# A change to a kernel

A Trainium2 kernel in Tile for eight cores. Each change is traced through the code before it is run; then its result is given, and at the end why.

## The inputs

From the reference program:

~~~python
D_MODEL = 1024
BATCH = 1
SEQ = 256
DEPTH = 1
MEM_LEN = 256
D_RNN = D_MODEL
LRU_HEADS = 16
LRU_HEAD_DIM = D_RNN // LRU_HEADS
LRU_CONV = 4
LRU_C = 8.0
D_CONV = D_MODEL
CONF_KERNEL = 31
N_BRANCH = 2
D_IN = 2 * D_RNN + 2 * D_CONV + N_BRANCH * D_MODEL
XA_HEADS = 4
XA_HEAD_DIM = D_MODEL // XA_HEADS
N_EXPERTS = 32
TOP_K = 4
D_EXPERT = D_MODEL
SWIGLU_ALPHA = 1.702
SWIGLU_LIMIT = 7.0
MOE_BLOCK = 256
NORM_EPS = 1e-5
kernel_name = "hybrid_rglru_conformer_xattn_moe_encoder"
~~~

The reference program's inputs, by name, type and shape, before any split over the cores:

~~~text
x: bfloat16 [1, 256, 1024]
mem: bfloat16 [1, 256, 1024]
norm_mix_g: bfloat16 [1, 1024]
w_in: bfloat16 [1, 1024, 6144]
b_branch_gate: bfloat16 [1, 2, 1024]
lru_conv_w: bfloat16 [1, 4, 1024]
lru_conv_b: bfloat16 [1, 1024]
lru_w_a: bfloat16 [1, 2, 16, 64, 64]
lru_b_a: bfloat16 [1, 2, 1024]
lru_w_i: bfloat16 [1, 2, 16, 64, 64]
lru_b_i: bfloat16 [1, 2, 1024]
lru_lambda: bfloat16 [1, 2, 1024]
w_rnn_out: bfloat16 [1, 1024, 1024]
conf_dw_w: bfloat16 [1, 31, 1024]
conf_dw_b: bfloat16 [1, 1024]
conf_ln_g: bfloat16 [1, 1024]
conf_ln_b: bfloat16 [1, 1024]
w_conf_out: bfloat16 [1, 1024, 1024]
w_out: bfloat16 [1, 1024, 1024]
norm_xa_g: bfloat16 [1, 1024]
norm_mem_g: bfloat16 [1, 1024]
xa_w_q: bfloat16 [1, 1024, 1024]
xa_w_kv: bfloat16 [1, 1024, 2048]
xa_w_o: bfloat16 [1, 1024, 1024]
norm_ffn_g: bfloat16 [1, 1024]
router_w: bfloat16 [1, 1024, 32]
router_b: bfloat16 [1, 32]
exp_w_up: bfloat16 [1, 32, 1024, 2048]
exp_b_up: bfloat16 [1, 32, 2048]
exp_w_down: bfloat16 [1, 32, 1024, 1024]
exp_b_down: bfloat16 [1, 32, 1024]
final_norm_g: bfloat16 [1024]
~~~

## The kernel

This version passes the check below. Parts that the changes do not touch are left out, as marked.

~~~python
import concourse.bass as bass
from concourse import mybir
BF = mybir.dt.bfloat16
F32 = mybir.dt.float32
I32 = mybir.dt.int32
AF = mybir.ActivationFunctionType
ALU = mybir.AluOpType
AX = mybir.AxisListType
ALL = ("core_a", "core_b", "hbm")
RG = [list(range(8))]
EPS = 1e-5
DEBUG = ""
NRING = 6
SLOT = 4096
NTMP = 10
CAP = 64
def input_shard_spec():
    col = (None, None, ALL)
    return {
        "b_branch_gate": col,
        "lru_conv_w": col,
        "lru_conv_b": (None, ALL),
        "lru_w_a": (None, None, ALL, None, None),
        "lru_b_a": col,
        "lru_w_i": (None, None, ALL, None, None),
        "lru_b_i": col,
        "lru_lambda": col,
        "w_rnn_out": col,
        "conf_dw_w": col,
        "conf_dw_b": (None, ALL),
        "conf_ln_g": (None, ALL),
        "conf_ln_b": (None, ALL),
        "w_conf_out": col,
        "w_out": col,
        "norm_xa_g": (None, ALL),
        "xa_w_q": (None, None, ("core_a", "core_b")),
        "xa_w_o": col,
        "norm_ffn_g": (None, ALL),
        "router_w": (None, ALL, None),
        "exp_w_up": (None, ALL, None, None),
        "exp_b_up": (None, ALL, None),
        "exp_w_down": (None, ALL, None, None),
        "exp_b_down": (None, ALL, None),
        "final_norm_g": (ALL,),
    }
def kernel(tc, ins, outs):
    nc = tc.nc
    V, S, G, T = nc.vector, nc.scalar, nc.gpsimd, nc.tensor
    out = outs[0]
    def dep(a, b):
        tc.add_manual_dep(
            a.ins, b.ins.name,
            mybir.DependencyInfo(mybir.DependencyClass.Sync, mybir.DependencyReason.DATA),
            reason="bounded load queue")
    with tc.sbuf_pool(name="cst", bufs=1) as cp, tc.sbuf_pool(name="tmp", bufs=NTMP) as tp, tc.sbuf_pool(name="big", bufs=1) as bp:
        names = [0]
        def sb(shape, dt=F32, pool=cp):
            names[0] += 1
            return pool.tile(shape, dt, name=f"t{names[0]}")
        def tmp(shape, dt=F32):
            return tp.tile(shape, dt, name="tmp")
        def at(off, shape, dt=BF):
            names[0] += 1
            return bp.tile(shape, dt, name=f"b{names[0]}", offset=int(off))
        BX = 0
        M1 = [24832 + i * SLOT for i in range(9)]
        M2 = [24832 + (9 + i) * SLOT for i in range(7)]
        M3 = [24832 + (16 + i) * SLOT for i in range(4)]
        RS = [24832 + (20 + i) * SLOT for i in range(NRING)]
        M4 = [24832 + (20 + NRING + i) * SLOT for i in range(3)]
        st_sb, stg = sb([128, 4]), sb([128, 8, 4])
        yr, yrg = sb([128, 512], BF), at(M3[0], [128, 8, 512])
        sl, slg = [sb([128, 256], BF) for _ in range(2)], [at(M3[2 + a], [128, 8, 256]) for a in range(2)]
        x2p, x2g = [sb([128, 97]) for _ in range(2)], [sb([128, 8, 97]) for _ in range(2)]
        rec = [sb([128, 8, 128], BF) for _ in range(2)]
        x3p, x3g = [sb([128, 65]) for _ in range(2)], [sb([128, 8, 65]) for _ in range(2)]
        mgo, oo = ([sb([128, 256], BF) for _ in range(2)] for _ in range(2))
        x1p = at(BX + 20512, [128, 4, 2, 129], F32)
        ident = sb([128, 128], BF)
        G.memset(ident[:], 0.0)
        G.affine_select(out=ident[:], in_=ident[:], compare_op=ALU.not_equal, fill=1.0, base=0,
                        pattern=[[-1, 128]], channel_multiplier=1)
        mhalf = sb([128, 4])
        V.memset(mhalf[:], -0.5)
        pid = nc.sync.partition_id()
        xt = at(M1[3], [128, 2, 1024])
        nc.sync.dma_start(out=xt[:], in_=ins["x"][0].rearrange("(a p) f -> p a f", p=128))
        R0, R1, R2 = sb([8, 128], BF), sb([50, 128], BF), sb([7, 128], BF)
        row = {}
        n = 0
        for nm, ap, cnt, eng in (
            ("gmix", ins["norm_mix_g"][0].rearrange("(k p) -> k p", p=128), 8, R0),
            ("dw", ins["conf_dw_w"][0], 31, R1),
            ("cw", ins["lru_conv_w"][0], 4, R1), ("cb", ins["lru_conv_b"][:, :], 1, R1),
            ("lam", ins["lru_lambda"][0], 2, R1), ("ba", ins["lru_b_a"][0], 2, R1), ("bi", ins["lru_b_i"][0], 2, R1),
            ("gmem", ins["norm_mem_g"][0].rearrange("(k p) -> k p", p=128), 8, R1),
            ("db", ins["conf_dw_b"][:, :], 1, 0), ("lg", ins["conf_ln_g"][:, :], 1, 0),
            ("lb", ins["conf_ln_b"][:, :], 1, 0), ("bg", ins["b_branch_gate"][0], 2, 0),
            ("gxa", ins["norm_xa_g"][:, :], 1, 0), ("gff", ins["norm_ffn_g"][:, :], 1, 0),
        ):
            n = {"dw": 8, "db": 60}.get(nm, n)
            row[nm] = (n, cnt, ap)
            if eng:
                n0 = n - (0 if eng is R0 else 8)
                (G if nm in ("lam", "ba", "bi", "gmem") else S).dma_start(out=eng[n0:n0 + cnt, :], in_=ap)
            if nm == "cb":
                S.activation(sb([128, 1])[:], mhalf[:, 0:1], AF.Tanh)
            n += cnt
        def small(*nms):
            for nm in nms:
                n, c, ap = row[nm]
                nc.sync.dma_start(out=R2[n - 60:n - 60 + c, :], in_=ap)
        wbd = at(M1[6] + 8960, [128, 4, 128])
        G.memset(wbd[:], 0.0)
        def gatew(gi, nm):
            for h in range(2):
                nc.sync.dma_start(
                    out=wbd[h * 64:(h + 1) * 64, gi:gi + 2, h * 64:(h + 1) * 64],
                    in_=ins[nm][0, :, h].rearrange("z i j -> i z j"))
        wi = at(M1[0], [128, 6, 8, 128])
        wv_in = ins["w_in"][0].rearrange("(k p) (s f) -> p s k f", p=128, s=6)
        def load_wi(s):
            nc.sync.dma_start(out=wi[:, s], in_=wv_in[:, s, :, bass.ds(pid * 128, 128)])
# ... lines 124 to 136 left out
        def colw(nm, off, rows="(p k) f -> p k f"):
            t = at(off, [128, 8, 128])
            nc.sync.dma_start(out=t[:], in_=ins[nm][0].rearrange(rows, p=128))
            return t
        rw, rbr, fgr, bup, bdn = sb([128, 32], BF), sb([1, 32], BF), sb([1, 128], BF), sb([64, 128], BF), sb([4, 1024], BF)
# ... lines 142 to 154 left out
        wo = colw("xa_w_o", M2[4] + 2048, "(k p) f -> p k f")
        order = RS + [M1[3], M1[1], M1[6], M1[7], M1[8], M1[0], M2[0], M1[2], M1[4], M1[5]] + M3 + [M2[3], M2[5], M2[6], M2[1], M2[2]] + M4 + [M2[4]]
        sched = [("u", 0), ("u", 1), ("d", 0), ("u", 2), ("d", 1), ("u", 3), ("d", 2), ("d", 3)]
        bank = {"u": [[] for _ in range(4)], "d": [[] for _ in range(4)]}
        srcs = []
        for kind, e in sched:
            for k in range(8 if kind == "u" else 4):
                if kind == "u":
                    src = ins["exp_w_up"][0, e, k * 128:(k + 1) * 128, :]
                    srcs.append((kind, e, [src[:, 0:1024], src[:, 1024:2048]]))
                else:
                    src = ins["exp_w_down"][0, e, k * 256:(k + 1) * 256, :]
                    srcs.append((kind, e, [src[0:128, :], src[128:256, :]]))
        done, freed = [0], [0]
        def halves_to(n_, ins_=None):
            while done[0] < min(n_, 2 * len(srcs)):
                i, h = divmod(done[0], 2)
                kind, e, src = srcs[i]
                if h == 0:
                    bank[kind][e].append(at(order[i % len(order)], [128, 2, 1024]))
                d = nc.sync.dma_start(out=bank[kind][e][-1][:, h], in_=src[h])
                if ins_ is not None:
                    dep(d, ins_)
                done[0] += 1
        def burst(n_, ins_=None):
            halves_to(min(done[0] + n_, 2 * len(order)), ins_)
        def used():
            freed[0] += 1
            halves_to(2 * (freed[0] + len(order)))
        burst(14)
        identf = sb([128, 128])
        V.tensor_copy(identf[:], ident[:])
        tri = sb([128, 128], BF)
        G.memset(tri[:], 1.0)
        G.affine_select(out=tri[:], in_=tri[:], compare_op=ALU.is_ge, fill=0.0, base=0,
                        pattern=[[1, 128]], channel_multiplier=-1)
        io_i = sb([128, CAP], I32)
        G.iota(io_i[:], pattern=[[1, CAP]], base=1, channel_multiplier=0)
        onesb = sb([128, 128], BF)
        V.memset(onesb[:], 1.0)
        onesf = sb([128, 128])
        V.memset(onesf[:], 1.0)
        iot = sb([128, CAP], BF)
        V.tensor_copy(iot[:], io_i[:])
        vpad = sb([128, 2, 286], BF)
        V.memset(vpad[:], 0.0)
        xpad = sb([128, 2, 259], BF)
        V.memset(xpad[:], 0.0)
        mg, og = ([at(M + a * SLOT, [128, 8, 256]) for a in range(2)] for M in (BX, BX + 8192))
        x1g = at(BX + 16384, [128, 8, 129], F32)
        cc_cm = tc.collective(replica_groups=RG, sems=15,
                              shared_outs=[t[:] for t in (stg, yrg, *slg, *mg, x1g, *og, *x2g, *rec, *x3g)])
        cc = cc_cm.__enter__()
        sem = list(cc.sems)
        H = [slice(a * 128, (a + 1) * 128) for a in range(2)]
        def split(dst, src):
            S.copy(dst[:, 0], src)
            return V.tensor_tensor(dst[:, 1], src, dst[:, 0], op=ALU.subtract)
        DEAL = "R (j k) f -> S (R j) k f"
        def gather(dst, src, pattern="R p f -> S p R f"):
            s = sem.pop()
            dst = dst[:]
            inc = cc.remote_dma_broadcast_einops(dst, src[:], remote_sem=s, repeat=pattern, sizes={"k": 8} if pattern is DEAL else None)
            cc.wait_inc(s, inc, acquire=[dst])
        def pow_m05(dst, src, n_):
            G.tensor_tensor(dst, src, mhalf[:, 0:n_], op=ALU.pow)
        def rstd_of(ss, n_=2):
            t = sb([128, n_])
            r = sb([128, n_])
            V.tensor_scalar(t[:], ss, 1.0 / 1024, EPS, op0=ALU.mult, op1=ALU.add)
            pow_m05(r[:], t[:], n_)
            return r
        fin_dbg = []
        psU_cm = tc.psum_pool(name="psU", bufs=1)
# ... lines 229 to 231 left out
        def ps(shape, dt=F32):
            return pp.tile(shape, dt, name="ps")
        def mm(o, l, r, i, n_):
            T.matmul(o, l, r, start=(i == 0), stop=(i == n_ - 1))
        wrm = sb([128, 512], BF)
        V.memset(wrm[:], 0.0)
        pw = ps([128, 512])
        vec = sb([128, 96])
        def rows(R, n, lo):
            p = ps([128, n], BF)
            T.transpose(p[:], R[:], ident[0:n, 0:n])
            V.tensor_copy(vec[:, lo:lo + n], p[:])
        def vc(nm, i=0, w=1):
            return vec[:, row[nm][0] + i:row[nm][0] + i + w]
        hvec = sb([128, 96])
        def hv(nm, i=0, w=1):
            return hvec[:, row[nm][0] + i:row[nm][0] + i + w]
# ... lines 249 to 252 left out
        def prep_vectors():
            V.tensor_scalar(hident[:], ident[:], 0.5, None, op0=ALU.mult)
            V.tensor_copy(vecb[:, 0:58], vec[:, 0:58])
            V.tensor_scalar(hvec[:, 0:58], vec[:, 0:58], 0.5, None, op0=ALU.mult)
            d0 = row["dw"][0] + 16
            G.tensor_tensor(dg[:, 16:31], hident[:].unsqueeze(1).to_broadcast([128, 15, 128]),
                            vecb[:, d0:d0 + 15].unsqueeze(2).to_broadcast([128, 15, 128]), op=ALU.mult)
        def taps(js):
            for j in js:
                V.tensor_scalar(dg[:, j], hident[:], vc("dw", j), None, op0=ALU.mult)
        def taps4():
            V.tensor_tensor(dg[:, 31:35], identf[:].unsqueeze(1).to_broadcast([128, 4, 128]),
                            vc("cw", 0, 4).unsqueeze(2).to_broadcast([128, 4, 128]), op=ALU.mult)
# ... lines 266 to 284 left out
        def prep_rows():
            pb = ps([128, 160])
            T.matmul(pb[:, 0:32], onesb[0:1, :], rbr[:], start=True, stop=True)
            T.matmul(pb[:, 32:160], onesb[0:1, :], fgr[:], start=True, stop=True)
            V.tensor_copy(bro[:], pb[:])
            V.tensor_copy(rwf[:], rw[:])
        def norm_stats(src):
            ss = sb([128, 2])
            junk, jv = tmp([128, 1024], BF), tmp([128, 1024], BF)
            V.tensor_tensor_reduce(out=jv[:], in0=src[:, 1], in1=src[:, 1], scale=1.0, scalar=0.0, op0=ALU.mult, op1=ALU.add, accum_out=ss[:, 1:2])
            S.activation(junk[:], src[:, 0], AF.Square, accum_out=ss[:, 0:1])
            return ss
        def norm_T(src, bs):
            pq = {b: ps([128, 2, 256], BF) for b in bs}
            for b in bs:
                for i in range(2):
                    for a in range(2):
                        k = 2 * b + i
                        T.transpose(pq[b][:, i, a * 128:(a + 1) * 128], src[:, a, k * 128:(k + 1) * 128], ident[:])
            return pq
        def norm_split(pq, gname, o):
            for b in pq:
                for i in range(2):
                    S.activation(o[:, 2 * b + i, 0], pq[b][:, i], AF.Copy, scale=vc(gname, 2 * b + i))
                for i in range(2):
                    kk = 2 * b + i
                    V.scalar_tensor_tensor(o[:, kk, 1], pq[b][:, i], vc(gname, kk), o[:, kk, 0], op0=ALU.mult, op1=ALU.subtract)
        def bcast_rows(cols):
            w = cols.shape[1]
            p = ps([128, w * 128])
            for j in range(w):
                T.matmul(p[:, j * 128:(j + 1) * 128], cols[:, j:j + 1].to_broadcast([128, 128]), identf[:], start=True, stop=True)
            return p
        ET = mybir.EngineType
# ... lines 319 to 323 left out
        def warm(n):
            p = pu2.tile([128, 512], F32, name="pu")
            for _ in range(n):
                T.matmul(p[:], wrm[:, 0:128], wrm[:], start=True, stop=True)
# ... lines 328 to 345 left out
        def zacc(p, s, lo=0, hi=16):
            for i in range(lo, hi):
                mm(p[:], wi[:, s, i // 2], hT[:, i // 2, i % 2], i, 16)
        def zout(p):
            o = tmp([128, 256])
            V.tensor_tensor(o[:], p[:], rbc[:], op=ALU.mult)
            return o
# ... lines 353 to 377 left out
        def conv(lo, hi):
            for j in range(lo, hi):
                mm(pc[:], dg[:, j // 2], vpad[:, j % 2, j // 2:j // 2 + 256], j, 62)
# ... lines 381 to 398 left out
        V.tensor_tensor_reduce(out=mjunk[:], in0=memt[:, 0], in1=memt[:, 0], scale=1.0, scalar=0.0, op0=ALU.mult, op1=ALU.add, accum_out=ssm[:, 0:1])
# ... lines 400 to 460 left out
        def keys(p, dt, lo, hi):
            for k in range(lo, hi):
                mm(p[:], wk[:, k // 2, dt * 128:(dt + 1) * 128], mT[:, k // 2, k % 2], k, 16)
        def values(mt):
            p = ps([128, 256])
            for k in range(16):
                mm(p[:], mT[:, k // 2, k % 2, mt * 128:(mt + 1) * 128], wv[:, k // 2], k, 16)
            return p
        def vout(mt, p):
            S.mul(Vm[:, mt], p[:], mr[:, mt:mt + 1])
# ... lines 471 to 492 left out
        def mm2(o, w, x, a=None):
            for k in range(16):
                c = (k % 2) * 256 if a is None else (k % 2) * 128
                mm(o[:], w[:, k // 2], x[:, k // 2, c:c + (256 if a is None else 128)], k, 16)
# ... lines 497 to 499 left out
        def merge(a):
            p = ps([128, 128])
            mm2(p, wcf, slg[a], a)
            V.scalar_tensor_tensor(tg1[:, H[a]], tg1[:, H[a]], 1.0, p[:], op0=ALU.add, op1=ALU.mult)
            V.tensor_tensor(tg0[:, H[a]], tg0[:, H[a]], tg1[:, H[a]], op=ALU.add)
            sent = split(mgo[a][:].rearrange("p (h t) -> p h t", h=2), tg0[:, H[a]])
            gather(mg[a], mgo[a], DEAL)
            return sent
# ... lines 508 to 528 left out
        inc = cc.remote_dma_broadcast_einops(x1g[:], x1p[:].rearrange("p j a c -> p (j a) c"), remote_sem=s_, rearrange="R p S c -> S p R c")
        cc.wait_inc(s_, inc, acquire=[x1g[:]])
        burst(12, sent)
        vout(0, values(0))
# ... lines 533 to 535 left out
        dri = sb([128, 128])
        V.tensor_reduce(t1[:], x1g[:, :, 128:129].rearrange("p r s -> p s r"), axis=AX.X, op=ALU.add)
        rs1 = rstd_of(t1[:], 1)
        V.tensor_scalar(sc1[:], rs1[:], 1.0 / 16, None, op0=ALU.mult)
        pq = [ps([128, 128]) for _ in range(2)]
        for dt in range(2):
            for k in range(16):
                mm(pq[dt][:], wq[:, k // 2, dt * 128:(dt + 1) * 128],
                   x1g[:, k // 2, (k % 2) * 64:(k % 2) * 64 + 64].bitcast(BF), k, 16)
            (S.copy if dt else V.tensor_copy)(q_t[:, dt], pq[dt][:])
        psc = ps([128, 256])
        for dt in range(2):
            mm(psc[:], q_t[:, dt], KT[:, dt], dt, 2)
        pv1 = values(1)
        V.tensor_reduce(mx[:], psc[:], axis=AX.X, op=ALU.max)
        V.scalar_tensor_tensor(nb[:], mx[:], -1.0, sc1[:], op0=ALU.mult, op1=ALU.mult)
        S.activation(Pf[:], psc[:], AF.Exp, scale=sc1[:], bias=nb[:], accum_out=sm[:])
        vout(1, pv1)
        V.reciprocal(ri[:], sm[:])
        V.tensor_scalar(dri[:], identf[:], ri[:], None, op0=ALU.mult)
        ppt = [ps([128, 128]) for _ in range(2)]
        for mt in range(2):
            T.matmul(ppt[mt][:], Pf[:, mt * 128:(mt + 1) * 128], dri[:], start=True, stop=True)
            (S.copy if mt else V.tensor_copy)(PT[:, mt], ppt[mt][:])
        for dt in range(2):
            po = ps([128, 128])
            for mt in range(2):
                mm(po[:], Vm[:, mt, dt * 128:(dt + 1) * 128], PT[:, mt], mt, 2)
            sent = split(oo[dt][:].rearrange("p (h t) -> p h t", h=2), po[:])
            gather(og[dt], oo[dt])
        burst(5, sent)
        warm(7)
        pw_ = [ps([128, 128]) for _ in range(2)]
        for dt in range(2):
            for a in range(2):
                for j in range(8):
                    mm(pw_[a][:], wo[:, j // 2 * 2 + dt], og[dt][:, j // 2 * 2 + a, (j % 2) * 128:(j % 2) * 128 + 128], dt * 8 + j, 16)
        x2T, xgf, xgb, sq2 = sb([128, 256]), tmp([128, 256]), sb([128, 256], BF), tmp([128, 256])
        for a in range(2):
# ... lines 575 to 578 left out
            pxl, ptx = ps([128, 33]), ps([128, 128], BF)
            T.matmul(pxl[:, 0:32], xgf[:, H[a]], rwf[:], start=True, stop=True)
            T.matmul(pxl[:, 32:33], sq2[:, H[a]], onesf[:, 0:1], start=True, stop=True)
            T.transpose(ptx[:], xgb[:, H[a]], ident[:])
            V.tensor_copy(x2p[a][:, 64:97], pxl[:])
            sent = V.tensor_copy(x2p[a][:, 0:64].bitcast(BF), ptx[:])
            gather(x2g[a], x2p[a])
        burst(2 * len(order), sent)
        pxt = ps([128, 2, 128])
        for a in range(2):
            T.transpose(pxt[:, a], x2T[:, H[a]], identf[:])
        x2tok = sb([128, 2, 128])
        S.copy(x2tok[:], pxt[:])
        lgt, m8, msk, ex = sb([128, 2, 32]), sb([128, 2, 8]), sb([128, 2, 32]), sb([128, 2, 32])
        nm, es, ei, rs2 = sb([128, 2]), sb([128, 2]), sb([128, 2]), [None] * 2
        gate, mo, gatef = sb([128, 2, 4], BF), sb([128, 2, 4], BF), sb([128, 2, 4])
        posm = sb([128, 2, 4])
        Sel, SelW = at(BX + 16384, [128, 2, 4, CAP]), at(BX + 17408, [128, 2, 4, CAP])
        hg = at(BX, [128, 8, 4 * CAP])
        pgat = [ps([128, 2, 4 * CAP]) for _ in range(4)]
        def route(a):
            s2, t2 = sb([128, 1]), sb([128, 32])
            V.tensor_reduce(s2[:], x2g[a][:, :, 96:97].rearrange("p r s -> p s r"), axis=AX.X, op=ALU.add)
            rs2[a] = rstd_of(s2[:], 1)
            V.tensor_reduce(t2[:], x2g[a][:, :, 64:96].rearrange("p r s -> p s r"), axis=AX.X, op=ALU.add)
            V.scalar_tensor_tensor(lgt[:, a], t2[:], rs2[a][:], rb, op0=ALU.mult, op1=ALU.add)
            V.max(m8[:, a], lgt[:, a])
            V.tensor_scalar(msk[:, a], lgt[:, a], m8[:, a, 3:4], None, op0=ALU.is_ge)
            V.tensor_copy(mo[:, a], msk[:, a, bass.ds(pidv * 4, 4)])
            ppos = ps([128, 4])
            if a:
                T.matmul(ppos[:], onesb[:], mo[:, 0], start=True, stop=False)
            T.matmul(ppos[:], tri[:], mo[:, a], start=(a == 0), stop=True)
            return ppos
        def select(a, es):
            for e in es:
                (G if a and e == 0 else V).tensor_scalar(Sel[:, a, e], iot[:], posm[:, a, e:e + 1], rs2[a][:], op0=ALU.is_equal, op1=ALU.mult)
        def pick(a):
            for k in range(8):
                T.matmul(pgat[k // 2][:, k % 2], x2g[a][:, k, 0:64].bitcast(BF), Sel[:, a].rearrange("p e c -> p (e c)"),
                         start=(a == 0 and k % 2 == 0), stop=(a == 1 and k % 2 == 1))
                if a and k % 2:
                    (V.tensor_copy if k % 4 == 1 else S.copy)(hg[:, k - 1:k + 1], pgat[k // 2][:])
        warm(7)
        pos0 = route(0)
        warm(3)
        V.tensor_tensor(posm[:, 0], pos0[:], mo[:, 0], op=ALU.mult)
        select(0, range(4))
        pick(0)
        warm(4)
        pos1 = route(1)
        warm(2)
        V.tensor_tensor(posm[:, 1], pos1[:], mo[:, 1], op=ALU.mult)
        select(1, range(4))
        pick(1)
        for a in range(2):
            V.tensor_scalar(nm[:, a:a + 1], m8[:, a, 0:1], -1.0, None, op0=ALU.mult)
            S.activation(ex[:, a], lgt[:, a], AF.Exp, bias=nm[:, a:a + 1])
        V.tensor_tensor(ex[:], ex[:], msk[:], op=ALU.mult)
        V.tensor_reduce(es[:], ex[:], axis=AX.X, op=ALU.add)
        V.reciprocal(ei[:], es[:])
        for a in range(2):
            V.tensor_scalar(gatef[:, a], ex[:, a, bass.ds(pidv * 4, 4)], ei[:, a:a + 1], None, op0=ALU.mult)
        V.tensor_copy(gate[:], gatef[:])
        for a in range(2):
            for e in range(4):
                V.tensor_scalar(SelW[:, a, e], iot[:], posm[:, a, e:e + 1], gatef[:, a, e:e + 1], op0=ALU.is_equal, op1=ALU.mult)
        order_cm.__exit__(None, None, None)
        pcnt, cmax, cmi, csum = ps([1, 8]), sb([1, 1]), sb([1, 1], I32), sb([1, 4])
        T.matmul(pcnt[:], onesb[:, 0:1], mo[:].rearrange("p a e -> p (a e)"), start=True, stop=True)
        V.tensor_copy(csum[:], pcnt[:, 0:4])
        V.tensor_tensor(csum[:], csum[:], pcnt[:, 4:8], op=ALU.add)
        V.tensor_reduce(cmax[:], csum[:], axis=AX.X, op=ALU.max)
        V.tensor_copy(cmi[:], cmax[:])
        gT, SWT = sb([4, 256], BF), at(BX + 18432, [128, 2, 256])
        def gate_T():
            pgt, psw = ps([4, 256], BF), ps([128, 2, 256], BF)
            for a in range(2):
                T.transpose(pgt[:, H[a]], gate[:, a], ident[:])
                for q in range(2):
                    T.transpose(psw[:, q, H[a]], SelW[:, a, 2 * q:2 * q + 2].rearrange("p e c -> p (e c)"), ident[:])
            V.tensor_copy(gT[:], pgt[:])
            S.copy(SWT[:], psw[:])
        acts = [None] * 4
        def up(e):
            pg = pu2.tile([128, 8, CAP], F32, name="pg")
            pu = pu2.tile([128, 8, CAP], F32, name="pu")
            def reg(f):
                return (pg if f < 8 else pu)[:, f % 8]
            for p, f in ((pg, 0), (pu, 8)):
                T.matmul(p[:], bup[:], ident[0:64, e * 16 + f:e * 16 + f + 8].unsqueeze(2).to_broadcast([64, 8, CAP]), start=True, stop=False)
            for k in range(8):
                w = wts[k][:].rearrange("p a b -> p (a b)")
                for f in range(16):
                    T.matmul(reg(f), w[:, f * 128:(f + 1) * 128], hg[:, k, e * CAP:(e + 1) * CAP], start=False, stop=(k == 7 and f % 8 == 7))
                used()
            g1, th, u1, t1_ = (tmp([128, 8, CAP]) for _ in range(4))
            if e < 3:
                act = acts[e] = tmp([128, 8, CAP], BF)[:]
            else:
                acts[e] = at(BX + 20480, [128, 8, 2 * CAP])
                act = acts[e][:, :, CAP:2 * CAP]
                G.memset(acts[e][:, :, 0:CAP], 0.0)
            V.tensor_scalar(g1[:], pg[:], 7.0, None, op0=ALU.min)
            S.activation(th[:], g1[:], AF.Tanh, scale=0.851)
            V.tensor_scalar(u1[:], pu[:], 7.0, -7.0, op0=ALU.min, op1=ALU.max)
            V.scalar_tensor_tensor(t1_[:], th[:], 1.0, g1[:], op0=ALU.add, op1=ALU.mult)
            V.scalar_tensor_tensor(act, u1[:], 1.0, t1_[:], op0=ALU.add, op1=ALU.mult)
        ysb = at(BX + 4096, [128, 8, 2, CAP])
        def down(e):
            py = pb2.tile([128, 8, CAP], F32, name="py")
            for f in range(8):
                w = wts[f // 2][:, f % 2]
                for c in range(8):
                    T.matmul(py[:, c], w[:, c * 128:(c + 1) * 128], acts[e][:, f], start=(f == 0 and c == 0), stop=(f == 7 and c == 7))
                if f % 2:
                    used()
            V.tensor_scalar(ysb[:, :, e % 2], py[:], 0.5, None, op0=ALU.mult)
        def add(y, w, last=False):
            for a in range(2):
                for h in range(2):
                    T.matmul(acc[a][h][:], w[:, H[a]], y[:, h * 512:(h + 1) * 512], start=False, stop=last)
        def combine():
            pt = pb2.tile([128, 8, 128], BF, name="pt")
            for c in range(8):
                T.transpose(pt[:, c], ysb[:, c].rearrange("p e s -> p (e s)"), ident[:])
            y = at(BX + 8192, [128, 1024])
            S.copy(y[:], pt[:].rearrange("p c s -> p (c s)"))
            return y
        y23 = at(BX + 10240, [128, 1024])
        def rows_2():
            pt = pb2.tile([64, 8, 128], BF, name="pt")
            for c in range(8):
                T.transpose(pt[:, c], ysb[:, c, 0], ident[:])
            S.copy(y23[0:64, :], pt[:].rearrange("p c s -> p (c s)"))
        def down_3():
            pl = [pu2.tile([128, 512], F32, name=nm) for nm in ("pg", "pu")]
            for f in range(8):
                w = wts[f // 2][:, f % 2]
                for h in range(2):
                    T.matmul(pl[h][:], acts[3][:, f], w[:, h * 512:(h + 1) * 512], start=(f == 0), stop=(f == 7))
                if f % 2:
                    used()
            S.mul(y23[64:128, 0:512], pl[0][64:128, :], 0.5)
            V.tensor_scalar(y23[64:128, 512:1024], pl[1][64:128, :], 0.5, None, op0=ALU.mult)
            add(y23, SWT[:, 1], True)
        def overflow():
            most = nc.values_load(cmi[0:1, 0:1], min_val=0, max_val=256, skip_runtime_bounds_check_because="a count of 256 tokens")
            sel, selw, swt = (at(BX + i * 512, [p, 256]) for i, p in ((0, 128), (1, 128), (2, CAP)))
            hx, actx, aT = at(BX + 1536, [128, 8, CAP]), at(BX + 2560, [CAP, 1024]), at(BX + 12288, [128, 8, CAP])
            yx = at(BX + 8192, [CAP, 1024])
            brow = at(BX + 13312, [1, 2048])
            def bank4(shape, dt=F32):
                return [pool.tile(shape, dt, name=nm) for pool, nm in ((pu2, "pg"), (pu2, "pu"), (pb2, "py"), (pb2, "pt"))]
            with tc.If(most > CAP, preferred_fallthrough_block=False):
                with tc.For_i(0, 3, 1):
                    V.tensor_scalar(posm[:], posm[:], -float(CAP), None, op0=ALU.add)
                    with tc.For_i(0, 4, 1) as e:
                        w = [at(order[i], [128, 2, 1024]) for i in range(12)]
                        for k in range(8):
                            nc.sync.dma_start(out=w[k][:].rearrange("p a b -> p (a b)"),
                                              in_=ins["exp_w_up"][0, bass.ds(e, 1), k * 128:(k + 1) * 128, :].rearrange("o p f -> p (o f)"))
                        for k in range(4):
                            nc.sync.dma_start(out=w[8 + k][:],
                                              in_=ins["exp_w_down"][0, bass.ds(e, 1), k * 256:(k + 1) * 256, :].rearrange("o (a p) f -> p (o a) f", p=128))
                        nc.sync.dma_start(out=brow[:], in_=ins["exp_b_up"][0, bass.ds(e, 1), :])
                        pick_, _, _, pT = bank4([128, 512])
                        pT = pT[:].bitcast(BF)
                        for a in range(2):
                            c = slice(a * CAP, (a + 1) * CAP)
                            V.tensor_scalar(sel[:, c], iot[:], posm[:, a, bass.ds(e, 1)], rs2[a][:], op0=ALU.is_equal, op1=ALU.mult)
                            V.tensor_scalar(selw[:, c], iot[:], posm[:, a, bass.ds(e, 1)], gatef[:, a, bass.ds(e, 1)], op0=ALU.is_equal, op1=ALU.mult)
                            T.transpose(pT[0:CAP, H[a]], selw[:, c], ident[:])
                            for k in range(8):
                                T.matmul(pick_[:, k * CAP:(k + 1) * CAP], x2g[a][:, k, 0:64].bitcast(BF), sel[:, c],
                                         start=(a == 0 and k == 0), stop=(a == 1 and k == 7))
                        V.tensor_copy(hx[:], pick_[:].rearrange("p (k c) -> p k c", k=8))
                        V.tensor_copy(swt[:], pT[0:CAP, 0:256])
                        pz = bank4([CAP, 512])
                        for q in range(4):
                            T.matmul(pz[q][:], onesb[0:1, 0:CAP], brow[:, q * 512:(q + 1) * 512], start=True, stop=False)
                        for k in range(8):
                            for q in range(4):
                                T.matmul(pz[q][:], hx[:, k], w[k][:].rearrange("p a b -> p (a b)")[:, q * 512:(q + 1) * 512], start=False, stop=(k == 7))
                        for h in range(2):
                            g1, th, u1, t1_ = (tmp([CAP, 512]) for _ in range(4))
                            V.tensor_scalar(g1[:], pz[h][:], 7.0, None, op0=ALU.min)
                            S.activation(th[:], g1[:], AF.Tanh, scale=0.851)
                            V.tensor_scalar(u1[:], pz[2 + h][:], 7.0, -7.0, op0=ALU.min, op1=ALU.max)
                            V.scalar_tensor_tensor(t1_[:], th[:], 1.0, g1[:], op0=ALU.add, op1=ALU.mult)
                            V.scalar_tensor_tensor(actx[:, h * 512:(h + 1) * 512], u1[:], 1.0, t1_[:], op0=ALU.add, op1=ALU.mult)
                        pa, p0, p1, _ = bank4([128, 512])
                        pa = pa[:].bitcast(BF)
                        for f in range(8):
                            T.transpose(pa[:, f * CAP:(f + 1) * CAP], actx[:, f * 128:(f + 1) * 128], ident[0:CAP, 0:CAP])
                        V.tensor_copy(aT[:], pa[:, 0:8 * CAP].rearrange("p (f c) -> p f c", f=8))
                        for f in range(8):
                            for h, p in enumerate((p0, p1)):
                                T.matmul(p[0:CAP, :], aT[:, f], w[8 + f // 2][:, f % 2, h * 512:(h + 1) * 512], start=(f == 0), stop=(f == 7))
                        for h, p in enumerate((p0, p1)):
                            V.tensor_scalar(yx[:, h * 512:(h + 1) * 512], p[0:CAP, :], 0.5, None, op0=ALU.mult)
                        add(yx, swt)
        for kind, e in sched:
            wts = bank[kind][e]
            if kind == "u":
                up(e)
                if e == 0:
                    gate_T()
                    psA_cm.__exit__(None, None, None)
                    psB_cm = tc.psum_pool(name="psB", bufs=1, reuse_waits="tile")
                    pb2 = psB_cm.__enter__()
                    acc = [[pb2.tile([128, 512], F32, name=f"acc{a}{h}") for h in range(2)] for a in range(2)]
            elif e < 3:
                down(e)
                if e == 0:
                    for a in range(2):
                        for h in range(2):
                            T.matmul(acc[a][h][:], gT[:, H[a]], bdn[:, h * 512:(h + 1) * 512], start=True, stop=False)
                if e == 1:
                    y01 = combine()
                if e == 2:
                    rows_2()
                    add(y01, SWT[:, 0])
            else:
                overflow()
                order_cm = tc.manual_schedule(engines={ET.PE, ET.DVE, ET.Activation, ET.Pool})
                order_cm.__enter__()
                epst, dum = sb([128, 1]), sb([128, 1])
                V.memset(epst[:], EPS)
                S.activation(dum[:], posm[:, 0, 0:1], AF.Copy)
                S.activation(dum[:], epst[:], AF.Sqrt)
                down_3()
        part = [at(BX + 4096 + a * 2048, [128, 1024]) for a in range(2)]
        ot = [at(BX + a * 2048, [128, 1024]) for a in range(2)]
        x3, ss3, jk, t3 = sb([128, 2, 128]), sb([128, 2]), sb([128, 128]), sb([128, 2])
        for a in range(2):
            S.copy(part[a][:, 0:512], acc[a][0][:])
            V.tensor_copy(part[a][:, 512:1024], acc[a][1][:])
            sm_ = sem.pop()
            inc = cc.remote_dma_broadcast_einops(rec[a][:], part[a][:], remote_sem=sm_, rearrange="R p (S c) -> S p R c")
            cc.wait_inc(sm_, inc, acquire=[rec[a][:]])
        pwm = pb2.tile([128, 512], F32, name="py")
        for _ in range(8):
            T.matmul(pwm[:], wrm[:, 0:128], wrm[:], start=True, stop=True)
        for a in range(2):
            pf = pu2.tile([128, 128], F32, name="pg" if a else "pu")
            for r in range(8):
                mm(pf[:], ident[:], rec[a][:, r], r, 8)
            V.tensor_tensor(x3[:, a], pf[:], x2tok[:, a], op=ALU.add)
            S.activation(jk[:], x3[:, a], AF.Square, accum_out=x3p[a][:, 64:65])
            V.tensor_tensor(x3p[a][:, 0:64].bitcast(BF), x3[:, a], fg, op=ALU.mult)
            gather(x3g[a], x3p[a])
        for a in range(2):
            V.tensor_reduce(t3[:, a:a + 1], x3g[a][:, :, 64:65].rearrange("p r s -> p s r"), axis=AX.X, op=ALU.add)
            S.activation(t3[:, a:a + 1], t3[:, a:a + 1], AF.Sqrt, scale=1.0 / 1024, bias=epst[:])
            V.reciprocal(t3[:, a:a + 1], t3[:, a:a + 1])
            V.tensor_scalar(ot[a][:].rearrange("p (r c) -> p r c", r=8), x3g[a][:, :, 0:64].bitcast(BF), t3[:, a:a + 1], None, op0=ALU.mult)
        for a in range(2):
            (S if a else nc.sync).dma_start(out=out[0, a * 128:(a + 1) * 128, :], in_=ot[a][:])
# ... lines 838 to 842 left out
~~~

## The check

Each version is built for the chip and then run in the instruction-level simulator with its race detector on. The run must end, and the outputs must be finite and agree with the reference within bounds. A version can fail by a data race, a semaphore race, a deadlock, NaN or inf, wrong values, a read of memory that it has not written, or a refusal by the build. The simulator fills memory that was never written with NaN and refuses most reads of bytes that still belong to an earlier tile. Tile gives a tile its slot at its first write; tiles of one tag take their slots in the order in which the code first writes them, while other ready work may be reordered; a deadlock over slots is found when the kernel is built. The race detector takes semaphore waits and drains, with what follows from them, as order. Queue order serves between TensorE's matmuls and transposes, except in the row-tile case below; on another engine it does not order a compute instruction's write after an earlier compute instruction's read, whatever the distance. It also counts as data races, when nothing orders them, two engines on one PSUM bank and 32-partition quadrant, reads included; two matmuls from different row tiles of one tiling mode into one bank and quadrant; and two Pool instructions in which different Q7 cores both read or both write the same 16 partitions, the cores being counted from each operand's start partition. A wait on an engine's compute instruction covers its earlier compute instructions. Most reads of SBUF or PSUM bytes last written under another tensor's name are refused, padding included.

## Change 1, to the kernel above

~~~diff
--- before.py
+++ after.py
@@ -10,10 +10,10 @@
 RG = [list(range(8))]
 EPS = 1e-5
 DEBUG = ""
-NRING = 6
+NRING = 8
 SLOT = 4096
 NTMP = 10
-CAP = 64
+CAP = 56
 def input_shard_spec():
     col = (None, None, ALL)
     return {
@@ -72,8 +72,8 @@
         yr, yrg = sb([128, 512], BF), at(M3[0], [128, 8, 512])
         sl, slg = [sb([128, 256], BF) for _ in range(2)], [at(M3[2 + a], [128, 8, 256]) for a in range(2)]
         x2p, x2g = [sb([128, 97]) for _ in range(2)], [sb([128, 8, 97]) for _ in range(2)]
-        rec = [sb([128, 8, 128], BF) for _ in range(2)]
-        x3p, x3g = [sb([128, 65]) for _ in range(2)], [sb([128, 8, 65]) for _ in range(2)]
+        rec = [at(BX + 12288 + a * 2048, [128, 8, 128]) for a in range(2)]
+        x3p, x3g = [sb([128, 65]) for _ in range(2)], [at(BX + o, [128, 8, 65], F32) for o in (8192, 22528)]
         mgo, oo = ([sb([128, 256], BF) for _ in range(2)] for _ in range(2))
         x1p = at(BX + 20512, [128, 4, 2, 129], F32)
         ident = sb([128, 128], BF)
@@ -188,14 +188,15 @@
         G.memset(tri[:], 1.0)
         G.affine_select(out=tri[:], in_=tri[:], compare_op=ALU.is_ge, fill=0.0, base=0,
                         pattern=[[1, 128]], channel_multiplier=-1)
-        io_i = sb([128, CAP], I32)
-        G.iota(io_i[:], pattern=[[1, CAP]], base=1, channel_multiplier=0)
+        io_i = sb([128, 64], I32)
+        G.iota(io_i[:], pattern=[[1, 64]], base=1, channel_multiplier=0)
         onesb = sb([128, 128], BF)
         V.memset(onesb[:], 1.0)
         onesf = sb([128, 128])
         V.memset(onesf[:], 1.0)
-        iot = sb([128, CAP], BF)
+        iot = sb([128, 64], BF)
         V.tensor_copy(iot[:], io_i[:])
+        V.memset(iot[:, CAP:64], 1000.0)
         vpad = sb([128, 2, 286], BF)
         V.memset(vpad[:], 0.0)
         xpad = sb([128, 2, 259], BF)
@@ -564,6 +565,14 @@
             sent = split(oo[dt][:].rearrange("p (h t) -> p h t", h=2), po[:])
             gather(og[dt], oo[dt])
         burst(5, sent)
+        pbu, pbd = ps([128, 64], BF), ps([128, 8, 4], BF)
+        bupc, bdnc, two3 = sb([128, 64]), sb([128, 8, 4]), sb([4, 128], BF)
+        T.transpose(pbu[:], bup[:], ident[0:64, 0:64])
+        for c in range(8):
+            T.transpose(pbd[:, c], bdn[:, c * 128:(c + 1) * 128], ident[0:4, 0:4])
+        V.tensor_copy(bupc[:], pbu[:])
+        V.tensor_copy(bdnc[:], pbd[:])
+        V.tensor_scalar(two3[:], identf[0:4, 3:4].to_broadcast([4, 128]), 2.0, None, op0=ALU.mult)
         warm(7)
         pw_ = [ps([128, 128]) for _ in range(2)]
         for dt in range(2):
@@ -591,9 +600,9 @@
         S.copy(x2tok[:], pxt[:])
         lgt, m8, msk, ex = sb([128, 2, 32]), sb([128, 2, 8]), sb([128, 2, 32]), sb([128, 2, 32])
         nm, es, ei, rs2 = sb([128, 2]), sb([128, 2]), sb([128, 2]), [None] * 2
-        gate, mo, gatef = sb([128, 2, 4], BF), sb([128, 2, 4], BF), sb([128, 2, 4])
+        mo, gatef = sb([128, 2, 4], BF), sb([128, 2, 4])
         posm = sb([128, 2, 4])
-        Sel, SelW = at(BX + 16384, [128, 2, 4, CAP]), at(BX + 17408, [128, 2, 4, CAP])
+        Sel, SelW = at(BX + 16384, [128, 2, 4, CAP]), at(BX + 17408, [128, 2, 4, 64])
         hg = at(BX, [128, 8, 4 * CAP])
         pgat = [ps([128, 2, 4 * CAP]) for _ in range(4)]
         def route(a):
@@ -612,7 +621,7 @@
             return ppos
         def select(a, es):
             for e in es:
-                (G if a and e == 0 else V).tensor_scalar(Sel[:, a, e], iot[:], posm[:, a, e:e + 1], rs2[a][:], op0=ALU.is_equal, op1=ALU.mult)
+                (G if a and e == 0 else V).tensor_scalar(Sel[:, a, e], iot[:, 0:CAP], posm[:, a, e:e + 1], rs2[a][:], op0=ALU.is_equal, op1=ALU.mult)
         def pick(a):
             for k in range(8):
                 T.matmul(pgat[k // 2][:, k % 2], x2g[a][:, k, 0:64].bitcast(BF), Sel[:, a].rearrange("p e c -> p (e c)"),
@@ -639,7 +648,6 @@
         V.reciprocal(ei[:], es[:])
         for a in range(2):
             V.tensor_scalar(gatef[:, a], ex[:, a, bass.ds(pidv * 4, 4)], ei[:, a:a + 1], None, op0=ALU.mult)
-        V.tensor_copy(gate[:], gatef[:])
         for a in range(2):
             for e in range(4):
                 V.tensor_scalar(SelW[:, a, e], iot[:], posm[:, a, e:e + 1], gatef[:, a, e:e + 1], op0=ALU.is_equal, op1=ALU.mult)
@@ -650,41 +658,43 @@
         V.tensor_tensor(csum[:], csum[:], pcnt[:, 4:8], op=ALU.add)
         V.tensor_reduce(cmax[:], csum[:], axis=AX.X, op=ALU.max)
         V.tensor_copy(cmi[:], cmax[:])
-        gT, SWT = sb([4, 256], BF), at(BX + 18432, [128, 2, 256])
+        SWT = at(BX + 18432, [128, 2, 256])
         def gate_T():
-            pgt, psw = ps([4, 256], BF), ps([128, 2, 256], BF)
+            psw = ps([128, 2, 256], BF)
             for a in range(2):
-                T.transpose(pgt[:, H[a]], gate[:, a], ident[:])
                 for q in range(2):
                     T.transpose(psw[:, q, H[a]], SelW[:, a, 2 * q:2 * q + 2].rearrange("p e c -> p (e c)"), ident[:])
-            V.tensor_copy(gT[:], pgt[:])
             S.copy(SWT[:], psw[:])
         acts = [None] * 4
+        def bias(e, f):
+            return bupc[:, e * 16 + f:e * 16 + f + 8].unsqueeze(2).to_broadcast([128, 8, CAP])
         def up(e):
             pg = pu2.tile([128, 8, CAP], F32, name="pg")
             pu = pu2.tile([128, 8, CAP], F32, name="pu")
             def reg(f):
                 return (pg if f < 8 else pu)[:, f % 8]
-            for p, f in ((pg, 0), (pu, 8)):
-                T.matmul(p[:], bup[:], ident[0:64, e * 16 + f:e * 16 + f + 8].unsqueeze(2).to_broadcast([64, 8, CAP]), start=True, stop=False)
             for k in range(8):
                 w = wts[k][:].rearrange("p a b -> p (a b)")
                 for f in range(16):
-                    T.matmul(reg(f), w[:, f * 128:(f + 1) * 128], hg[:, k, e * CAP:(e + 1) * CAP], start=False, stop=(k == 7 and f % 8 == 7))
+                    T.matmul(reg(f), w[:, f * 128:(f + 1) * 128], hg[:, k, e * CAP:(e + 1) * CAP], start=(k == 0 and f % 8 == 0), stop=(k == 7 and f % 8 == 7))
                 used()
             g1, th, u1, t1_ = (tmp([128, 8, CAP]) for _ in range(4))
             if e < 3:
                 act = acts[e] = tmp([128, 8, CAP], BF)[:]
             else:
-                acts[e] = at(BX + 20480, [128, 8, 2 * CAP])
-                act = acts[e][:, :, CAP:2 * CAP]
-                G.memset(acts[e][:, :, 0:CAP], 0.0)
-            V.tensor_scalar(g1[:], pg[:], 7.0, None, op0=ALU.min)
+                acts[e] = at(BX + 20480, [128, 8, 128])
+                act = acts[e][:, :, 64:64 + CAP]
+                G.memset(acts[e][:, :, 0:64], 0.0)
+                G.memset(acts[e][:, :, 64 + CAP:128], 0.0)
+            V.tensor_tensor(g1[:], pg[:], bias(e, 0), op=ALU.add)
+            V.tensor_scalar(g1[:], g1[:], 7.0, None, op0=ALU.min)
             S.activation(th[:], g1[:], AF.Tanh, scale=0.851)
-            V.tensor_scalar(u1[:], pu[:], 7.0, -7.0, op0=ALU.min, op1=ALU.max)
+            V.tensor_tensor(u1[:], pu[:], bias(e, 8), op=ALU.add)
+            V.tensor_scalar(u1[:], u1[:], 7.0, -7.0, op0=ALU.min, op1=ALU.max)
             V.scalar_tensor_tensor(t1_[:], th[:], 1.0, g1[:], op0=ALU.add, op1=ALU.mult)
             V.scalar_tensor_tensor(act, u1[:], 1.0, t1_[:], op0=ALU.add, op1=ALU.mult)
-        ysb = at(BX + 4096, [128, 8, 2, CAP])
+        ysb = at(BX + 4096, [128, 8, 2, 64])
+        G.memset(ysb[:, :, :, CAP:64], 0.0)
         def down(e):
             py = pb2.tile([128, 8, CAP], F32, name="py")
             for f in range(8):
@@ -693,11 +703,11 @@
                     T.matmul(py[:, c], w[:, c * 128:(c + 1) * 128], acts[e][:, f], start=(f == 0 and c == 0), stop=(f == 7 and c == 7))
                 if f % 2:
                     used()
-            V.tensor_scalar(ysb[:, :, e % 2], py[:], 0.5, None, op0=ALU.mult)
-        def add(y, w, last=False):
+            V.scalar_tensor_tensor(ysb[:, :, e % 2, 0:CAP], py[:], 0.5, bdnc[:, :, e:e + 1].to_broadcast([128, 8, CAP]), op0=ALU.mult, op1=ALU.add)
+        def add(y, w, first=False, last=False):
             for a in range(2):
                 for h in range(2):
-                    T.matmul(acc[a][h][:], w[:, H[a]], y[:, h * 512:(h + 1) * 512], start=False, stop=last)
+                    T.matmul(acc[a][h][:], w[:, H[a]], y[:, h * 512:(h + 1) * 512], start=first, stop=last)
         def combine():
             pt = pb2.tile([128, 8, 128], BF, name="pt")
             for c in range(8):
@@ -713,25 +723,27 @@
             S.copy(y23[0:64, :], pt[:].rearrange("p c s -> p (c s)"))
         def down_3():
             pl = [pu2.tile([128, 512], F32, name=nm) for nm in ("pg", "pu")]
+            for h in range(2):
+                T.matmul(pl[h][:], two3[:], bdn[:, h * 512:(h + 1) * 512], start=True, stop=False)
             for f in range(8):
                 w = wts[f // 2][:, f % 2]
                 for h in range(2):
-                    T.matmul(pl[h][:], acts[3][:, f], w[:, h * 512:(h + 1) * 512], start=(f == 0), stop=(f == 7))
+                    T.matmul(pl[h][:], acts[3][:, f], w[:, h * 512:(h + 1) * 512], start=False, stop=(f == 7))
                 if f % 2:
                     used()
             S.mul(y23[64:128, 0:512], pl[0][64:128, :], 0.5)
             V.tensor_scalar(y23[64:128, 512:1024], pl[1][64:128, :], 0.5, None, op0=ALU.mult)
-            add(y23, SWT[:, 1], True)
+            add(y23, SWT[:, 1], last=True)
         def overflow():
             most = nc.values_load(cmi[0:1, 0:1], min_val=0, max_val=256, skip_runtime_bounds_check_because="a count of 256 tokens")
             sel, selw, swt = (at(BX + i * 512, [p, 256]) for i, p in ((0, 128), (1, 128), (2, CAP)))
-            hx, actx, aT = at(BX + 1536, [128, 8, CAP]), at(BX + 2560, [CAP, 1024]), at(BX + 12288, [128, 8, CAP])
+            hx, actx, aT = at(BX + 1536, [128, 8, CAP]), at(BX + 2560, [CAP, 1024]), at(order[17], [128, 8, CAP])
             yx = at(BX + 8192, [CAP, 1024])
-            brow = at(BX + 13312, [1, 2048])
+            brow, brow2 = at(order[18], [1, 2048]), at(order[17] + 1024, [1, 1024])
             def bank4(shape, dt=F32):
                 return [pool.tile(shape, dt, name=nm) for pool, nm in ((pu2, "pg"), (pu2, "pu"), (pb2, "py"), (pb2, "pt"))]
             with tc.If(most > CAP, preferred_fallthrough_block=False):
-                with tc.For_i(0, 3, 1):
+                with tc.For_i(0, -(-256 // CAP) - 1, 1):
                     V.tensor_scalar(posm[:], posm[:], -float(CAP), None, op0=ALU.add)
                     with tc.For_i(0, 4, 1) as e:
                         w = [at(order[i], [128, 2, 1024]) for i in range(12)]
@@ -742,17 +754,19 @@
                             nc.sync.dma_start(out=w[8 + k][:],
                                               in_=ins["exp_w_down"][0, bass.ds(e, 1), k * 256:(k + 1) * 256, :].rearrange("o (a p) f -> p (o a) f", p=128))
                         nc.sync.dma_start(out=brow[:], in_=ins["exp_b_up"][0, bass.ds(e, 1), :])
+                        nc.sync.dma_start(out=brow2[:], in_=ins["exp_b_down"][0, bass.ds(e, 1), :])
+                        V.tensor_scalar(brow2[:], brow2[:], 2.0, None, op0=ALU.mult)
                         pick_, _, _, pT = bank4([128, 512])
                         pT = pT[:].bitcast(BF)
                         for a in range(2):
                             c = slice(a * CAP, (a + 1) * CAP)
-                            V.tensor_scalar(sel[:, c], iot[:], posm[:, a, bass.ds(e, 1)], rs2[a][:], op0=ALU.is_equal, op1=ALU.mult)
-                            V.tensor_scalar(selw[:, c], iot[:], posm[:, a, bass.ds(e, 1)], gatef[:, a, bass.ds(e, 1)], op0=ALU.is_equal, op1=ALU.mult)
+                            V.tensor_scalar(sel[:, c], iot[:, 0:CAP], posm[:, a, bass.ds(e, 1)], rs2[a][:], op0=ALU.is_equal, op1=ALU.mult)
+                            V.tensor_scalar(selw[:, c], iot[:, 0:CAP], posm[:, a, bass.ds(e, 1)], gatef[:, a, bass.ds(e, 1)], op0=ALU.is_equal, op1=ALU.mult)
                             T.transpose(pT[0:CAP, H[a]], selw[:, c], ident[:])
                             for k in range(8):
                                 T.matmul(pick_[:, k * CAP:(k + 1) * CAP], x2g[a][:, k, 0:64].bitcast(BF), sel[:, c],
                                          start=(a == 0 and k == 0), stop=(a == 1 and k == 7))
-                        V.tensor_copy(hx[:], pick_[:].rearrange("p (k c) -> p k c", k=8))
+                        V.tensor_copy(hx[:], pick_[:, 0:8 * CAP].rearrange("p (k c) -> p k c", k=8))
                         V.tensor_copy(swt[:], pT[0:CAP, 0:256])
                         pz = bank4([CAP, 512])
                         for q in range(4):
@@ -772,9 +786,11 @@
                         for f in range(8):
                             T.transpose(pa[:, f * CAP:(f + 1) * CAP], actx[:, f * 128:(f + 1) * 128], ident[0:CAP, 0:CAP])
                         V.tensor_copy(aT[:], pa[:, 0:8 * CAP].rearrange("p (f c) -> p f c", f=8))
+                        for h, p in enumerate((p0, p1)):
+                            T.matmul(p[0:CAP, :], onesb[0:1, 0:CAP], brow2[:, h * 512:(h + 1) * 512], start=True, stop=False)
                         for f in range(8):
                             for h, p in enumerate((p0, p1)):
-                                T.matmul(p[0:CAP, :], aT[:, f], w[8 + f // 2][:, f % 2, h * 512:(h + 1) * 512], start=(f == 0), stop=(f == 7))
+                                T.matmul(p[0:CAP, :], aT[:, f], w[8 + f // 2][:, f % 2, h * 512:(h + 1) * 512], start=False, stop=(f == 7))
                         for h, p in enumerate((p0, p1)):
                             V.tensor_scalar(yx[:, h * 512:(h + 1) * 512], p[0:CAP, :], 0.5, None, op0=ALU.mult)
                         add(yx, swt)
@@ -790,15 +806,11 @@
                     acc = [[pb2.tile([128, 512], F32, name=f"acc{a}{h}") for h in range(2)] for a in range(2)]
             elif e < 3:
                 down(e)
-                if e == 0:
-                    for a in range(2):
-                        for h in range(2):
-                            T.matmul(acc[a][h][:], gT[:, H[a]], bdn[:, h * 512:(h + 1) * 512], start=True, stop=False)
                 if e == 1:
                     y01 = combine()
                 if e == 2:
                     rows_2()
-                    add(y01, SWT[:, 0])
+                    add(y01, SWT[:, 0], first=True)
             else:
                 overflow()
                 order_cm = tc.manual_schedule(engines={ET.PE, ET.DVE, ET.Activation, ET.Pool})
~~~

### Trace

1. The diff in order.
 - `NRING` 6 to 8, `CAP` 64 to 56: ring slots, the length of `order`, and every CAP-shaped tile.
 - `rec` and `x3g` leave the `cst` pool for fixed offsets in BX: 12288, 14336, 8192, 22528.
 - `iot` stays 64 wide, and its last 8 columns become 1000.
 - New `pbu`, `pbd` (PSUM tag "ps") and `bupc`, `bdnc`, `two3` (SBUF).
 - `gate`, `gT`, `pgt` are removed. `SelW` is 64 wide, `Sel` is 56.
 - `up` drops the bias matmul for Vector adds. `acts[3]` is padded to 128, and `ysb` to 64 with a Pool memset.
 - `down` adds the bias; `add` gains `first`; `down_3` starts with `two3`.
 - `overflow`: `aT`, `brow`, `brow2` move to `order[17]` and `order[18]`; trip count and bias rows change.
 - The `gT`/`bdn` start of `acc` is removed.

2. Ring. `order` has 8+10+4+5+3+1 = 31 entries (29 before), and `srcs` has 4·8+4·4 = 48. `burst(14)` fills 7 tiles, all now in `RS`; before, the seventh went to M1[3]. The last bursts stop at 62 halves, and `used()` allows 2·(1+31) = 64 after the first release, so tile 31 goes to `order[0]` once tile 0 is consumed. Down 3 is tiles 44 to 47, in `order[13]` to `order[16]`. `overflow` uses `order[0..11]`, last holding tiles 31 to 42, all consumed by down 2. `order[17]` (M1[5]) and `order[18]` (M3[0]) held tiles 17 and 18 of down 0. None of these is live. `aT` takes 896 bytes, `brow2` bytes 1024 to 3072 of that slot, `brow` 4096: all fit.

3. BX map in bytes. `mg` 0–8192, `og` 8192–16384, `x1g` 16384–20512, `x1p` 20512–24640. Later: `hg` 0–3584, `ysb` 4096–6144, `y01` 8192–10240, `y23` 10240–12288, `Sel` 16384–17280, `SelW` 17408–18432, `SWT` 18432–19456, `acts[3]` 20480–22528. New: `rec` 12288–16384 over `og[1]`; `x3g[0]` 8192–10272 over `og[0]`, `y01` and the first 32 bytes of `y23`; `x3g[1]` 22528–24608 over `x1p`. All end below 24832.

4. Can a peer write `rec` while this core still reads `og[1]`? A peer sends `rec` after its `acc`, which needs its `hg`, which needs `x2g` from every core. This core sends `x2p` after its `pw_` matmuls read `og[1]`. So the send follows the read through semaphores. Until then 12288–16384 has no other tenant: the old `aT` (12288) and `brow` (13312), which an early peer would have overwritten during `overflow`, are gone from there.

5. `x3g[1]` over `x1p`: a peer that sends `x3g` has passed `rec` waits on all cores, and each core had received `x1g` before that. The outgoing reads of `x1p` precede those arrivals. Ordered.

6. `x3g[0]` over `y01`, `yx` and the head of `y23`. `y01` and `yx` are read by matmuls issued before the last `add`, and `part[0]` reads `acc[0]` after them; TensorE matmuls complete in program order. The head of `y23` is also read by `acc[1][0]`, which `part[0]` does not cover. Can a peer's `x3g[0]` write meet that read? The first loop runs for both `a` before the second loop: `cc.wait_inc(sm_, inc, acquire=[rec[a][:]])` is written for `rec[0]` and `rec[1]`, then `gather(x3g[0], x3p[0])`. If these waits stand on the queue that issues the sends, the peer's send follows arrival of this core's `rec[1]`, hence `acc[1]`. The printed code does not show the waiting engine. In time, the write also comes after a whole exchange. This stays the thinnest order.

7. `shared_outs` at the entry of `cc` now lists overlapping regions (`og[1]` with `rec`). If entry claimed every listed tile, `og` and `rec` would wait on each other. The statement given is that a slot comes at first write, and each gather names its destination through `acquire=[dst]`, in the order og, rec, x3g. No printed line makes the entry a write, so no fault follows from the print.

8. PSUM in `up`: `pg` is 8·56·4 = 1792 bytes, one bank. `start=(k == 0 and f % 8 == 0)` clears the bank's bits once; f = 1..7 at k = 0 find clear bits and overwrite, then k = 1..7 add. The Trainium skill's PSUM page gives this idiom for groups at disjoint columns. `pgat` halves of 224 columns likewise fit: 1792 bytes.

9. Bias values. `bupc[p, e*16+f]` is the transpose of `bup`, the same value the removed matmul put in column f. `V.tensor_tensor(g1[:], pg[:], bias(e, 0))` has one PSUM input and one SBUF input, as the PSUM page asks. `pbd[:, c]` gives `bdn[e, c*128+p]`; `down` forms 0.5·py + b, and its gate multiplies both. The transposes start at partition 0 with ident 64×64 and 4×4; each output of 4 or 64 bf16 is even and aligned. `two3` is 2 in row 3 and 0 elsewhere, so `down_3` gets 2·bdn[3], later halved.

10. Slots of "ps": `pbu` and `pbd` are freed by Vector copies written before `pw_` is evacuated, and nothing they need comes after `pw_`. The pool's line is left out, but later code holds four `pgat` beside `ppos`, so at least five slots are implied. No cycle. The loads of `bup` and `bdn` are not in the printed lines.

11. Padding. `SelW` compares 64 columns, and 1000 never equals a position up to 256, so columns 56..63 are 0. `ysb[:, :, :, CAP:64]` is zeroed by Pool under its own name before `combine` reads it. `acts[3]` 0:64 and 120:128 are zeroed, and 64:120 is written by Vector; every byte `down_3` reads is written. Rows 120..127 of `y23` hold a finite bias times a zero weight. The Pool memsets start at partition 0, so cores match partitions.

12. `acc` start. Order u0 u1 d0 u2 d1 u3 d2 d3: `add(y01, ..., first=True)` in d2 writes each full `acc` bank with start; `overflow` and `down_3` add; only `down_3` stops. Nothing touches `acc` earlier.

13. `overflow` arithmetic: ceil(256/56)−1 = 4 passes, positions up to 280. `pick_[:, 0:8*CAP]` is 448 columns. `brow2`, doubled, starts `p0` and `p1`, then f = 0..7 add; the result is halved. Reads of `sel`, `swt`, `yx` stay within 2·56 columns or 56 rows.

14. Space: +8192 big, −4096 `rec`, −4160 `x3g`, +640 new constants, −528 `gate` and `gT`: about +48 bytes. The total cannot be formed from the print, and growth is small.

15. Weighing. Values, PSUM flags, padding and ring slots close. The riskiest new access is a peer's write of `x3g[0]` into bytes 10240–10272 that `acc[1]` reads as `y23`; the two `wait_inc` lines written before the first `gather(x3g[0], ...)` are what order it. Next is the overlap inside `shared_outs`, which could make the build find a slot cycle. Neither is shown to fail, so the forecast is a pass with moderate confidence.

Verdict before the run: it passes the check (chance of passing: 60 in 100).

### Result

The version deadlocked.

~~~text
concourse.bass_interp.DeadlockException: Deadlock detected!
Tile b13_115 (needed by I-240, InstRemoteDMABroadcastHostgenTriggerAnt from kernel.py::208) is waiting for a slot of tag 'offset=12288 bytes=2048 bufs=1 align_bytes=32' of pool 'big' (bufs=1); live tiles on the bytes of that tag's free slots: b64_237.
Tile b14_116 (needed by I-240, InstRemoteDMABroadcastHostgenTriggerAnt from kernel.py::208) is waiting for a slot of tag 'offset=14336 bytes=2048 bufs=1 align_bytes=32' of pool 'big' (bufs=1); live tiles on the bytes of that tag's free slots: b64_237.
Tile b17_119 (needed by I-240, InstRemoteDMABroadcastHostgenTriggerAnt from kernel.py::208) is waiting for a slot of tag 'offset=8192 bytes=2080 bufs=1 align_bytes=32' of pool 'big' (bufs=1); live tiles on the bytes of that tag's free slots: b63_236.
Tile b96_608 (needed by I-609, InstDMACopy from kernel.py::175) is waiting for a slot of tag 'offset=28928 bytes=4096 bufs=1 align_bytes=32' of pool 'big' (bufs=1); live tiles on the bytes of that tag's free slots: b32_152.
Tile b174_1317 (needed by I-1318, InstDMACopy from kernel.py::175) is waiting for a slot of tag 'offset=106752 bytes=4096 bufs=1 align_bytes=32' of pool 'big' (bufs=1); all of that tag's slots are held by b46_195.
Tile b175_1336 (needed by I-1337, InstDMACopy from kernel.py::175) is waiting for a slot of tag 'offset=110848 bytes=4096 bufs=1 align_bytes=32' of pool 'big' (bufs=1); all of that tag's slots are held by b47_198.
Tile b176_1355 (needed by I-1356, InstDMACopy from kernel.py::175) is waiting for a slot of tag 'offset=114944 bytes=4096 bufs=1 align_bytes=32' of pool 'big' (bufs=1); all of that tag's slots are held by b48_201.
Tile b177_1374 (needed by I-1375, InstDMACopy from kernel.py::175) is waiting for a slot of tag 'offset=119040 bytes=4096 bufs=1 align_bytes=32' of pool 'big' (bufs=1); all of that tag's slots are held by b49_204.
[cut]
~~~

## Trying a fix

I-240 is the collective's entry at kernel.py::208. It needs slots for all of `shared_outs`. By offset, `b13_115` and `b14_116` are `rec`, blocked by `b64_237`, `og[1]`; `b17_119` is `x3g[0]`, blocked by `b63_236`, `og[0]`. One instruction claims both generations, so neither can be released first. The new `rec` and `x3g` offsets set this off. `x3g[1]`, claimed there too, would also block the later first write of `x1p`. The load entries are likely stalled behind it; the list is cut. A repair needs disjoint claimed tiles, or reuse under the same tile. Views of `og[1]` serve `rec`: nothing else takes 12288 to 16384 later. `x2p` and `x2g` serve the last exchange. Returning all to `cst` would cost 8256 bytes beside the larger ring.

~~~diff
--- before.py
+++ after.py
@@ -73,6 +73,5 @@
         sl, slg = [sb([128, 256], BF) for _ in range(2)], [at(M3[2 + a], [128, 8, 256]) for a in range(2)]
         x2p, x2g = [sb([128, 97]) for _ in range(2)], [sb([128, 8, 97]) for _ in range(2)]
-        rec = [at(BX + 12288 + a * 2048, [128, 8, 128]) for a in range(2)]
-        x3p, x3g = [sb([128, 65]) for _ in range(2)], [at(BX + o, [128, 8, 65], F32) for o in (8192, 22528)]
+        x3p, x3g = x2p, x2g
         mgo, oo = ([sb([128, 256], BF) for _ in range(2)] for _ in range(2))
         x1p = at(BX + 20512, [128, 4, 2, 129], F32)
@@ -203,7 +202,8 @@
         V.memset(xpad[:], 0.0)
         mg, og = ([at(M + a * SLOT, [128, 8, 256]) for a in range(2)] for M in (BX, BX + 8192))
+        rec = [og[1][:, a * 4:(a + 1) * 4].rearrange("p r (h c) -> p (r h) c", h=2) for a in range(2)]
         x1g = at(BX + 16384, [128, 8, 129], F32)
         cc_cm = tc.collective(replica_groups=RG, sems=15,
-                              shared_outs=[t[:] for t in (stg, yrg, *slg, *mg, x1g, *og, *x2g, *rec, *x3g)])
+                              shared_outs=[t[:] for t in (stg, yrg, *slg, *mg, x1g, *og, *x2g)])
         cc = cc_cm.__enter__()
         sem = list(cc.sems)
@@ -828,6 +828,6 @@
             V.tensor_copy(part[a][:, 512:1024], acc[a][1][:])
             sm_ = sem.pop()
-            inc = cc.remote_dma_broadcast_einops(rec[a][:], part[a][:], remote_sem=sm_, rearrange="R p (S c) -> S p R c")
-            cc.wait_inc(sm_, inc, acquire=[rec[a][:]])
+            inc = cc.remote_dma_broadcast_einops(rec[a], part[a][:], remote_sem=sm_, rearrange="R p (S c) -> S p R c")
+            cc.wait_inc(sm_, inc, acquire=[rec[a]])
         pwm = pb2.tile([128, 512], F32, name="py")
         for _ in range(8):
~~~

The entry now claims only disjoint tiles, and `x1p` no longer meets one. Peers write the views of `og[1]` only after this core's `x2p` sends, which follow its reads. They rewrite `x2g` only after its `rec` sends, which follow `overflow` and the last `add`. Columns 65 to 96 resend old finite values. `cst` shrinks by 576 bytes. The main risks are a destination view inside a shared tile, the unprinted space total and a fault hidden behind the deadlock. Chance of passing: 70 in 100.

The patched version passed the check.

The run confirms that the build no longer stops and that the check passes; the patched version was not run on a chip. The patch cures the fault and keeps CAP 56, NRING 8 and the bias changes. It gives up the compact last exchange: 97 words per partition go out instead of 65. "which follow `overflow` and the last `add`" is too strong: `rec[0]` waits for `acc[0]` only, which suffices for `x2g[0]`. No run tested the `rec` and `x2g` reuses apart.

## Why change 1 failed

The deciding rule comes from the message: the collective's entry needs a slot for each listed destination long before that destination's own gather. By the hunk headers, line 208 is `cc = cc_cm.__enter__()`. No line from the creation of `og` to there writes it, so the entry itself claimed it. Before the change `rec` and `x3g` were `cst` tiles of their own, so no two listed destinations shared bytes.

On a chip. The build stops while the instructions are being ordered, so no program exists and nothing reaches a chip.

The trace in hindsight. Step 7 asked the right question and closed it wrongly: "No printed line makes the entry a write, so no fault follows from the print." It assumed that each destination takes its slot at its own gather. The printed list handed all destinations to `tc.collective` at once, and 8192–10272 and 12288–16384 each appear in it twice; that collision could have been ranked first.

Steps 4 to 6 rest on the same idea of tenants in turn. The order that step 4 gives between a peer's `rec` write and this core's reads of `og[1]` holds, and the patch uses it. Steps 5 and 6 have a further gap: with `x3g[1]` held on 22528–24608 and `x3g[0]` on 8192–10272 from the entry, `x1p`, `y01` and `y23` likely could not get their bytes (not run).

Step 15 closes `x3g[0]` over `y23` by the `wait_inc` lines. `cc.wait_inc` holds no engine by default; it orders later accesses of its `acquire` buffers. `x3p[0]` needs only `rec[0]`, hence `acc[0]`, so those lines do not order a peer's `x3g[0]` write after this core's `acc[1]` matmuls read `y23` (not run). In the patched version the two share no bytes: `y23` stays at 10240, and the last exchange lands in `x2g`, in the `cst` pool.

To carry over. When destinations in a collective's `shared_outs` are moved to fixed offsets, check every pair in the list for shared bytes, and every other tile against bytes held from the collective's entry to the last read. Buffers meant to follow one another there can be views of one listed tile, provided that each remote write is ordered after the reads of the earlier contents.
